# A change to a kernel

A Trainium2 kernel in raw Bass. Each change is traced through the code before it is run; then its result is given, and at the end why.

## The inputs

From the reference program:

~~~python
D_MODEL = 2048
BATCH = 1
SEQ = 256
DEPTH = 1
N_MIXERS = 2
EPS = 1e-6
ML_HEADS = 8
ML_DQK = 128
ML_DV = 256
ML_CHUNK = 64
GATE_CAP = 15.0
SW_HEADS = 32
SW_KV_HEADS = 4
SW_HEAD_DIM = 64
SW_WINDOW = 128
SW_BLOCK = 128
D_FF = 5632
CONV_WIDTH = 3
kernel_name = "hybrid_mlstm_swa_convffn_adaln"
_drawn_inputs = setup_inputs
def setup_inputs(seed: int = 0) -> dict:
    key = jax.random.key(seed)
    ks = jax.random.split(key, 24)
    D, F = D_MODEL, D_FF
    H = ML_HEADS
    ml_in = 2 * H * ML_DQK + 2 * H * ML_DV + 2 * H
    sw_in = (SW_HEADS + 2 * SW_KV_HEADS) * SW_HEAD_DIM
    def nrm(k, shape, scale):
        return jax.random.normal(k, shape, jnp.float32) * scale
    f_bias = jnp.linspace(3.0, 6.0, H, dtype=jnp.float32)
    gate_bias = jnp.concatenate([nrm(ks[4], (H,), 0.1), f_bias + nrm(ks[5], (H,), 0.1)])
    return {
        "x": nrm(ks[0], (BATCH, SEQ, D), 1.0),
        "c": nrm(ks[1], (BATCH, D), 1.0),
        "l0_w_mod": nrm(ks[2], (D, 6 * D), 0.5 * D ** -0.5),
        "l0_b_mod": nrm(ks[3], (6 * D,), 0.01),
        "l0_w_in": nrm(ks[6], (D, ml_in), D ** -0.5),
        "l0_gate_bias": gate_bias,
        "l0_h_norm": 1.0 + nrm(ks[7], (H * ML_DV,), 0.02),
        "l0_w_out": nrm(ks[8], (H * ML_DV, D), (H * ML_DV) ** -0.5),
        "l0_w_up": nrm(ks[9], (D, 2 * F), D ** -0.5),
        "l0_conv_w": nrm(ks[10], (CONV_WIDTH, 2 * F), CONV_WIDTH ** -0.5),
        "l0_conv_b": nrm(ks[11], (2 * F,), 0.01),
        "l0_w_down": nrm(ks[12], (F, D), F ** -0.5),
        "l1_w_mod": nrm(ks[13], (D, 6 * D), 0.5 * D ** -0.5),
        "l1_b_mod": nrm(ks[14], (6 * D,), 0.01),
        "l1_w_qkv": nrm(ks[15], (D, sw_in), D ** -0.5),
        "l1_q_norm": 1.0 + nrm(ks[16], (SW_HEAD_DIM,), 0.02),
        "l1_k_norm": 1.0 + nrm(ks[17], (SW_HEAD_DIM,), 0.02),
        "l1_sinks": nrm(ks[18], (SW_HEADS,), 1.0),
        "l1_w_out": nrm(ks[19], (SW_HEADS * SW_HEAD_DIM, D), (SW_HEADS * SW_HEAD_DIM) ** -0.5),
        "l1_w_up": nrm(ks[20], (D, 2 * F), D ** -0.5),
        "l1_conv_w": nrm(ks[21], (CONV_WIDTH, 2 * F), CONV_WIDTH ** -0.5),
        "l1_conv_b": nrm(ks[22], (2 * F,), 0.01),
        "l1_w_down": nrm(ks[23], (F, D), F ** -0.5),
    }
def setup_inputs(seed=0):
    import zlib
    import numpy as np
    out = dict(_drawn_inputs(seed))
    spreads = {}
    factors = {'l0_b_mod': 4.938, 'l0_h_norm': 78.974, 'l0_conv_b': 87.613}
    for name, (base, spread) in spreads.items():
        noise = np.random.default_rng([zlib.crc32(name.encode()), seed]).standard_normal(out[name].shape)
        drawn = base * np.exp(spread * noise) if base else spread * noise
        out[name] = __import__('jax').numpy.asarray(drawn.astype(out[name].dtype))
    for name, factor in factors.items():
        out[name] = (out[name] * factor).astype(out[name].dtype)
    return out
~~~

## The kernel

This version passes the check below. Parts that the changes do not touch are left out, as marked.

~~~python
import concourse.bass as bass
from concourse import mybir
from contextlib import ExitStack
def hybrid_mlstm_convffn_adaln_kernel(nc, x_d, c_d, w_mod, b_mod, w_in, gate_bias, h_norm, w_out,
                                      w_up, conv_w, conv_b, w_down, out_d):
    f32 = mybir.dt.float32
    f32r = mybir.dt.float32r
    ALU = mybir.AluOpType
    ACT = mybir.ActivationFunctionType
    ds = bass.ds
    P = 128
    SEQ, D = x_d.shape[1], x_d.shape[2]
    TB = SEQ // P
    KT = D // P
    H = gate_bias.shape[0] // 2
    DV = h_norm.shape[0] // H
    DK = (w_in.shape[1] - 2 * H * DV - 2 * H) // (2 * H)
    F = w_down.shape[0]
    FT = F // P
    COL_K, COL_V, COL_O, COL_G = H * DK, 2 * H * DK, 2 * H * DK + H * DV, 2 * H * DK + 2 * H * DV
    EPS, GATE_CAP = 1e-6, 15.0
    QUARTER = 512
# ... lines 23 to 25 left out
    K_FIRST = 6
    PAIRS = (K_FIRST // 2, (KT - K_FIRST) // 2)
    PASS = ([("V", j) for j in range(4)] + [("O", j) for j in range(4)]
# ... lines 29 to 31 left out
    STRIPS = len(PASS[0])
    V_PASS1 = STRIPS * PAIRS[0]
    V_VO = V_PASS1 + 4 * PAIRS[1]
    V_OUT = V_PASS1 + STRIPS * PAIRS[1]
# ... lines 36 to 50 left out
    SUMS_AT = (7, 11)
# ... lines 52 to 61 stand in the diff
    assert len(MOD_SLOT) == 3 * KT
    MOD_WIDE = 2 * KT
# ... lines 64 to 79 stand in the diff
            return ctx.enter_context(nc.semaphore(name))
        KB = 1024
        BASE = (nc.sbuf_base + 63) // 64 * 64
        def place(name, shape, offset, dt=f32):
            return nc.alloc_sbuf_tensor_at(name, shape, dt, offset=BASE + offset)
        raw = place("raw", [P, 4, UNIT], 0)
# ... lines 86 to 93 stand in the diff
        g_bc = place("g_bc", [P, D], 96 * KB)
        m_bc = [place(f"m_bc{h}", [P, SEQ], ROW_KB[h] * KB) for h in range(H)]
        x = place("x", [P, TB, D], 104 * KB)
        hm = place("hm", [P, KT, 2, SEQ], 120 * KB, f32r)
        hm_hi, hm_lo = hm[:, :, 0, :], hm[:, :, 1, :]
        hm_full = place("hm_full", [P, KT, 2, SEQ], 120 * KB)
        xnT = hm_full[:, :, 1, :]
# ... lines 101 to 138 left out
        ident = place("ident", [P, P], tail)
# ... lines 140 to 146 stand in the diff
        c_wide = place("c_wide", [P, KT // 4 + 1, P], V_END)
# ... lines 148 to 151 left out
        cT = place("cT", [P, KT], tail + 6144)
        hnT = place("hnT", [P, KT], tail + 6208)
        cvT = place("cvT", [P, 4 * 2 * FT], tail + 6272)
        scale_p = place("scale_p", [P, KT], tail + 7680)
        shift_p = place("shift_p", [P, KT], tail + 7744)
# ... lines 157 to 160 left out
        ps = ctx.enter_context(nc.psum_tensor("ps", [P, 8, 512], f32))
# ... lines 162 to 169 left out
        pool_step = sem("pool_step")
# ... lines 171 to 177 stand in the diff
        raw_done = sem("raw_done")
        w_hi_made = sem("w_hi_made")
        half_done = sem("half_done")
# ... lines 181 to 187 left out
        colsum_done = sem("colsum_done")
# ... lines 189 to 192 left out
        sc_made = sem("sc_made")
# ... lines 194 to 197 left out
        xT_ready = sem("xT_ready")
        xT_copied = sem("xT_copied")
# ... lines 200 to 203 left out
        hm_hi_made, hm_scaled, hm_made = sem("hm_hi_made"), sem("hm_scaled"), sem("hm_made")
# ... lines 205 to 215 left out
        rows_summed, rows_copied = sem("rows_summed"), sem("rows_copied")
# ... lines 217 to 234 left out
        SUM_BANK = (3, 0)
# ... lines 236 to 239 left out
        def mod_place(k):
# ... lines 241 to 250 left out
            return mod_raw[:, s, :], mod_in[s], K_THREE // 2 + turn + 1
        def raw_half(v):
# ... lines 253 to 269 stand in the diff
            behind = n == 1 and k >= 2
            c0 = (k - 2 if behind else k) * WIDE[n]
            return ps[:, SUM_BANK[n] + int(behind), c0:c0 + WIDE[n]]
# ... lines 273 to 285 left out
        def wait_from_1(engine, semaphore, count):
            if count > 0:
                engine.wait_ge(semaphore, count)
# ... lines 289 to 296 left out
        def _(sp):
# ... lines 298 to 322 left out
            def wait_m0(i):
                added, summed = m0_added(i)
                sp.wait_ge(m0_used, added)
                sp.wait_ge(m0_summed, summed)
            def load_m0(i):
# ... lines 328 to 330 left out
                if i == 15:
                    for j in range(2):
                        sp.dma_start(m0[:, i % 8, j * M0_COLS:(j + 1) * M0_COLS],
                                     w_mod[rows + j * P:rows + (j + 1) * P,
                                           MOD_ORDER[n]:MOD_ORDER[n] + M0_COLS])\
                          .then_inc(m0_last if j else m0_in[i % 8], 16)
                    return
# ... lines 338 to 360 stand in the diff
                    sp.wait_ge(raw_done, RAW0 + vh - 6 + 1)
                sp.dma_start(raw_half(vh)
                             .rearrange("p (k n) -> p k n", k=2),
                             w_in[2 * kp * P:2 * (kp + 1) * P, col:col + QUARTER]
                             .rearrange("(k p) n -> p k n", p=P)).then_inc(half_in[vh % 8], 16)
# ... lines 366 to 373 stand in the diff
                load(U_UP[n] + r, a_src(w_up, col), KT, plus)
            for t in range(TB):
# ... lines 376 to 391 stand in the diff
                load_due_mods(V_OUT + 2 * r)
                load_due_mods(V_OUT + 2 * r + 1)
                if r == 10:
                    sp.wait_ge(hT_ready, H)
                    for t in range(TB):
                        sp.dma_start(x[:, t, :], x_d[0, t * P:(t + 1) * P, :]).then_inc(x_in[t], 16)
# ... lines 398 to 445 left out
        def _(pool):
# ... lines 447 to 460 left out
            def clear_acc(n):
                nc.gpsimd.memset(acc[:, n % 2, :], 0.0).then_inc(acc_cleared, 1)
                pool.wait_ge(acc_cleared, n + 1)
                col = MOD_ORDER[n]
                pool.dma_start(acc[0:1, n % 2, :], b_mod[col:col + D].rearrange("(a n) -> a n", a=1))\
                    .then_inc(acc_ready[n % 2], 16)
            pool.wait_ge(sq_made, TB)
# ... lines 468 to 480 stand in the diff
                    hi = wg[:, n, j, :].rearrange("p (k h) -> p k h", h=H)
                    lo = wg[:, n, 2 + j, :].rearrange("p (k h) -> p k h", h=H)
# ... lines 483 to 488 stand in the diff
                nc.gpsimd.affine_select(out=own, in_=own, compare_op=ALU.is_ge, fill=0.0, base=0,
# ... lines 490 to 523 left out
            def add_y(i):
                for t in range(TB):
                    pool.wait_ge(y_scaled, 4 + 2 * i + t + 1)
                    part = x[:, t, ds(i * QUARTER, QUARTER)]
                    nc.gpsimd.tensor_tensor(part, part, y_tmp[:, t, :], ALU.add).then_inc(x_added, 1)
            for t in range(TB):
                pool.wait_ge(x_in[t], 32)
# ... lines 531 to 537 stand in the diff
            for n, tiles in enumerate(CHUNKS):
                with pool.Fori(0, tiles // 2) as i:
                    for k in range(2):
                        pair = F_TILE[n] + k
                        part = ds((2 * i + k) * SEQ, SEQ)
# ... lines 543 to 556 left out
        def _(act):
            def split_hi(v, plus=0):
                if v >= 2 * N_UNITS:
                    return
                if v < V_OUT:
                    act.wait_ge(half_in[v % 8], 16 * (v // 8 + 1))
                elif v % 2 == 0:
                    act.wait_ge(raw_in[v // 2 % 4], 16 * ((v - V_OUT) // 8 + 1) + 2 * plus)
                if v >= 2 * U_LAST:
                    act.wait_ge(raw_gated, 2 * (v - 2 * U_LAST) + 2)
                nc.scalar.activation(w_hi[:, v % 4, :], raw_half(v), ACT.Copy).then_inc(w_hi_made, 1)
# ... lines 568 to 573 left out
            def slot_hi(p):
                wait_from_1(act, half_done, p)
                split_hi(p + 3)
# ... lines 577 to 585 left out
            def normalise(n):
                act.wait_ge(rstd_made, n + 1)
                for t in range(TB):
                    nc.scalar.activation(xn0[:, t, :], x[:, t, :], ACT.Copy,
                                         scale=rstd[:, t:t + 1]).then_inc(xn_made, 1)
            def copy_xT0():
                for g in range(KT // 2):
                    act.wait_ge(xT_ready, g + 1)
                    nc.scalar.activation(xnT[:, 2 * g:2 * g + 2, :],
                                         ps[:, 4 + g % 4, :].rearrange("p (k t) -> p k t", k=2),
                                         ACT.Copy).then_inc(xT_copied, 1)
            def modulate_hi(n, first, last):
                for k in range(first, last):
# ... lines 599 to 604 stand in the diff
# ... lines 605 to 610 left out
            nc.scalar.activation(cT[:], ps[:, 0, 0:KT], ACT.Copy).then_inc(params_made, 1)
# ... lines 612 to 621 left out
            nc.scalar.activation(hnT[:], ps[:, 1, 0:KT], ACT.Copy).then_inc(params_made, 1)
            copy_xT0()
            def scale_shift(n, count, src, out, plus_one):
                act.wait_ge(colsum_done, count)
                if plus_one:
                    nc.scalar.activation(out, src, ACT.Copy, bias=1.0).then_inc(sc_made, 1)
                else:
# ... lines 629 to 643 stand in the diff
                             .then_inc(evac0, 1)
            def seed_strip(m):
                if m == STRIPS:
                    act.wait_ge(evac0, 2 * (STRIPS - 1))
                elif m == STRIPS + 1:
                    act.wait_ge(evac0, 2 * STRIPS)
# ... lines 650 to 654 left out
            def take_strip(m):
                for b in range(2):
                    nc.scalar.activation(strip_sums(1, m)[b], bank_heads(1, m, b), ACT.Copy)\
                             .then_inc(evac1, 1)
                if m + 2 < 2 * STRIPS:
                    seed_strip(m + 2)
# ... lines 661 to 690 left out
            def copy_kqT(s):
# ... lines 692 to 694 left out
                for b in range(2):
# ... lines 696 to 744 stand in the diff
                nc.scalar.activation(g_rows[n][:], ps[:, bank, :], ACT.Copy).then_inc(g_copied, 1)
# ... lines 746 to 807 left out
            for f in range(33):
# ... lines 809 to 814 left out
# ... lines 815 to 831 stand in the diff
                if f in (20, 23, 29):
                    take_z((20, 23, 29).index(f))
# ... lines 834 to 840 left out
            for k in range(KT):
                act.wait_ge(t_made, k + 1)
                nc.scalar.activation(hm_hi[:, k, :], xnT[:, k, :], ACT.Identity,
                                     bias=shift_p[:, k:k + 1]).then_inc(hm_hi_made, 1)
# ... lines 845 to 854 stand in the diff
            def take_y(n, q):
                if n:
                    act.wait_ge(y_seeded, 2 * (4 * (n - 1) + q) + 2)
                for t in range(TB):
                    nc.scalar.activation(y_acc[:, t, q * QUARTER:(q + 1) * QUARTER],
                                         ps[:, 2 * (q % 2) + t, :], ACT.Copy).then_inc(y_taken, 1)
# ... lines 861 to 946 left out
        def _(dve):
# ... lines 948 to 973 left out
            def add_m0(i):
# ... lines 975 to 978 left out
                part = acc[:, n, 0:M0_COLS]
                for j in m0_adds(i):
                    if i == 15 and j == 1:
                        dve.wait_ge(m0_last, 16)
                    wait_from_1(dve, m0_used, m0_added(i - 1)[0] + m0_adds(i).index(j))
# ... lines 984 to 995 stand in the diff
                for k in range(first, last):
                    dve.wait_ge(hm_hi_made, n * KT + k + 1)
                    nc.vector.tensor_scalar(xnT[:, k, :], xnT[:, k, :], scale_p[:, k:k + 1],
# ... lines 999 to 1007 stand in the diff
# ... lines 1008 to 1014 left out
            for j in range(KT // 4 + 1):
                rt = min(4 * j, KT - 2)
                nc.vector.tensor_scalar(c_wide[:, j, :], ones[:], cT[:, rt:rt + 1], None,
                                        ALU.mult).then_inc(c_wide_made, 1)
# ... lines 1019 to 1021 left out
# ... lines 1022 to 1028 stand in the diff
                if k == 0:
                    split_lo(0)
                dve.wait_ge(hm_scaled, k + 1)
                dve.wait_ge(hm_hi_made, k + 1)
                nc.vector.tensor_tensor(hm_lo[:, k, :], hm_first[:, k, :], hm_hi[:, k, :].bitcast(f32),
                                        ALU.subtract).then_inc(hm_made, 1)
            split_lo(1)
# ... lines 1036 to 1050 stand in the diff
                    nc.vector.tensor_tensor(g_sum[:], g_sum[:], ps[0:G_ROWS, 2, SEQ:2 * SEQ], ALU.add)\
# ... lines 1052 to 1055 left out
                if e == -1:
# ... lines 1057 to 1067 left out
                    dve.wait_ge(m_made, 1)
# ... lines 1069 to 1078 stand in the diff
                h = head_at(e, E_SCORES + 2)
# ... lines 1080 to 1195 left out
            def normalise(k):
                dve.wait_ge(z_made, k + 1)
                nc.vector.tensor_tensor(xnT[:, k, :], xnT[:, k, :], ps[:, 0, 0:SEQ], ALU.mult)\
# ... lines 1199 to 1211 stand in the diff
                if k >= 2:
# ... lines 1213 to 1282 left out
        def _(pe):
# ... lines 1284 to 1341 left out
            def first_in_half():
                bank = strip_banks(0)
                for part in range(3):
# ... lines 1345 to 1348 left out
                    for k in range(2):
# ... lines 1350 to 1354 left out
                        for t in range(TB):
                            rows = (hm_lo if part == 2 else hm_hi)[:, k, t * P:(t + 1) * P]
                            last = mm(ps[:, bank + t, :], rows, weights, start=(part == 0 and k == 0),
                                      stop=False, skip_group_check=True)
                last.then_inc(half_done, 1)
            def in_half(vh):
# ... lines 1361 to 1367 stand in the diff
                        pe.wait_ge(seeded, 2 * (m - STRIPS + 1))
# ... lines 1369 to 1383 stand in the diff
                        mm(out, s_hi, hi, start=(k == 0), stop=False, skip_group_check=True)
                        mm(out, s_hi, lo, start=False, stop=False, skip_group_check=True)
# ... lines 1386 to 1388 left out
                    if m % STRIPS == 0:
                        pe.wait_ge(hm_made, k + 1)
# ... lines 1391 to 1410 left out
            def tiled_sums(n, bank, starts, width):
                for j, c0 in enumerate(starts):
                    last = mm(ps[32 * j:32 * (j + 1), bank, 0:width], ones[:, 0:32],
                              acc[:, n % 2, c0:c0 + width], start=True, stop=True)
                return last
            def turn_rows(s, bank, width):
                pe.wait_ge(rows_copied, s + 1)
                for b in range(width // P):
# ... lines 1419 to 1429 stand in the diff
            def transpose_x0():
                pe.wait_ge(xn_made, TB)
                pe.wait_ge(params_made, 2)
                for g in range(KT // 2):
                    wait_from_1(pe, xT_copied, g - 3)
# ... lines 1435 to 1446 left out
            nc.tensor.transpose(ps[:, 1, 0:KT], hn_rows[:], ident[0:KT, 0:KT]).then_inc(params_T, 1)
# ... lines 1448 to 1454 stand in the diff
                              skip_group_check=True)
# ... lines 1456 to 1462 stand in the diff
                    if n == 1 and k == 1:
                        last.then_inc(pair_summed, 1)
                last.then_inc(colsum_done, 1)
# ... lines 1466 to 1479 left out
            def gate_sums(k0):
                if k0 == 0:
                    pe.wait_ge(wg_made, 8)
                    pe.wait_ge(hm_made, KT)
                    pe.wait_ge(params_made, 2)
                for k in range(k0, k0 + 2):
                    c0 = k // 4 * 4 * F_ROW0 + k % 4 * H
                    both = hm[:, k, :, :].rearrange("p a t -> p (a t)")
                    last = mm(ps[0:2 * F_ROW0 + G_ROWS, 2, :],
                              wg_cols[:, c0:c0 + 2 * F_ROW0 + G_ROWS], both,
                              start=(k == 0), stop=(k == KT - 1))
                if k0 == KT - 2:
                    last.then_inc(g_ready, 1)
# ... lines 1493 to 1515 stand in the diff
                            last = mm(ps[:, 3, c0:c0 + H], row[:, t * P:(t + 1) * P], ident[0:H, 0:H],
# ... lines 1517 to 1576 left out
            for r in range(16):
# ... lines 1578 to 1587 left out
                for half in range(2):
# ... lines 1589 to 1592 left out
                    if r == 4 and half == 0:
                        pe.wait_ge(mod_done, 2 + 2 * KT)
# ... lines 1595 to 1603 stand in the diff
# ... lines 1604 to 1637 left out
            def unit_half(c, r, k0):
# ... lines 1639 to 1644 left out
                last.then_inc(half_done, 1)
            act_hi3 = act_hi[:].rearrange("p (k t) -> p k t", k=16)
            act_lo3 = act_lo[:].rearrange("p (k t) -> p k t", k=16)
# ... lines 1648 to 1654 stand in the diff
            unit_half(7, 3, KT // 2)
            pe.wait_ge(up_made, 1)
            for n, tiles in enumerate(CHUNKS):
# ... lines 1658 to 1660 left out
                groups = tiles // 4
# ... lines 1662 to 1698 left out
~~~

## The check

Each version is built for the chip and then run in the instruction-level simulator with its race detector on. The run must end, and the outputs must be finite and agree with the reference within bounds. A version can fail by a data race, a semaphore race, a deadlock, NaN or inf, wrong values, a read of memory that it has not written, or a refusal by the build. The simulator fills memory that was never written with NaN and refuses most reads of bytes that still belong to an earlier tile.

## Change 1, to the kernel above

~~~diff
--- before.py
+++ after.py
@@ -52,10 +52,20 @@
     FIRST_HALVES = [2 * r for r in range(4)] + [2 * r + 1 for r in range(4)]
     C_SH1, C_SC1, C_G1, C_SH2, C_SC2, C_G2 = (D * n for n in range(6))
     MOD_ORDER = [C_SC1, C_SH1, C_G1, C_SC2, C_SH2, C_G2]
-    M0_COLS, M1_COLS = K_FIRST * P, (KT - K_FIRST) * P
-    WIDE = (85, 128)
+    K_RAMP, K_MORE = 4, 12
+    M0_COLS, MB_COLS = K_RAMP * P, (K_FIRST - K_RAMP) * P
+    M1_COLS = ((K_MORE - K_FIRST) * P, (KT - K_MORE) * P)
+    M1_FROM = (K_FIRST, K_MORE)
+    M1_GROUPS = ((3, 2 * P), (4, P))
+    M1_TILES = 4 * KT
+    WIDE = (P, P)
+    ORDER = [(m, kp) for m in range(3) for kp in range(2)] + [(m, 2) for m in range(3)] \
+        + [(m, kp) for m in range(3, STRIPS) for kp in range(PAIRS[0])] \
+        + [(STRIPS + m, 3 + kp) for m in range(2) for kp in range(3)] \
+        + [(STRIPS + m, 6 + kp) for m in range(2) for kp in range(2)] \
+        + [(m, kp) for m in range(STRIPS + 2, 2 * STRIPS) for kp in range(3, 8)]
     MODS_ALONE = 2 * KT
-    MOD_SLOT = [V_PASS1 + p for p in (5, 7, 8, 10, 12, 13, 15, 17, 18)] \
+    MOD_SLOT = [V_PASS1 + p for p in (8, 9, 10, 11, 12, 13, 15, 17, 18)] \
         + [V_VO + e for e in (0, 1, 3, 4, 6, 8, 9, 11, 13, 14, 16, 18, 19, 21, 23, 24, 26, 28, 29, 31, 33, 34,
                               36, 38)] \
         + [V_OUT + f for f in (2, 4, 5, 7, 9, 10, 12, 13, 15, 17, 19, 21, 23, 26, 28)]
@@ -64,16 +74,22 @@
     WIDE_LOADS = KT // 4
     V_SIX, K_THREE = 48, 6
     MOD_USES = K_THREE // 2 + (MOD_WIDE - K_THREE + 1) // 3
-    MOD_LOAD = [V_PASS1 + 5, V_PASS1 + 6] + [max(V_PASS1 + 6, p + 11) for p in MOD_SLOT[:K_THREE]] \
+    MOD_LOAD = [V_PASS1 + 9, V_PASS1 + 9] + [max(V_PASS1 + 9, p + 11) for p in MOD_SLOT[:K_THREE]] \
         + [V_SIX + 7] + [p + 10 for p in MOD_SLOT[K_THREE:MOD_WIDE - 3]] \
         + [p + 11 for p in MOD_SLOT[MOD_WIDE - 2:MOD_WIDE]] \
         + [V_OUT + 11, V_OUT + 11] + [max(V_OUT + 11, p + 11) for p in MOD_SLOT[MOD_WIDE:-4]]
     E_SCORES, E_PV, E_HT, E_HEAD = 6, 10, 14, 5
     E_GSUM = 14
-    GROUP = 3 * P
-    GATES_AT = [V_PASS1 + 7 + n for n in range(KT // 2)]
+    GROUP = 2 * P
+    ROW_WIDTH = (2 * P, 2 * P, P, P, QUARTER)
+    ROWS_SUMMED = (18, 31, V_PASS1, V_PASS1 + 5)
+    ROWS_TURNED = (20, 32, V_PASS1 + 2, V_PASS1 + 5)
+    ROWS_COPIED = (19, 32, V_PASS1 + 1, V_PASS1 + 6)
+    SCALES_TAKEN = (21, 33, V_PASS1 + 3, V_PASS1 + 6)
+    MODULATED = (34, 35, V_PASS1, V_PASS1 + 6, V_PASS1 + 7)
+    GATES_AT = [V_PASS1 + n for n in (10, 10, 11, 12, 12, 13, 14, 14)]
     ROW_KB = (96, 97, 98, 99, 100, 102, 111, 112)
-    KQ_TURN = [PAIRS[1] * (s + 1) + 1 for s in range(4)]
+    KQ_TURN = [9] + [PAIRS[1] * (s + 1) + 1 for s in range(1, 4)]
     KQ_COPY = [r + 2 for r in KQ_TURN]
     with ExitStack() as ctx:
         def sem(name):
@@ -86,8 +102,8 @@
         mod_third = place("mod_third", [P, UNIT], 24 * KB)
         mod_raw = place("mod_raw", [P, 2, UNIT], 32 * KB)
         m0 = place("m0", [P, 8, 2 * M0_COLS], 0)
-        m1 = [place(f"m1_{s}", [P, M1_COLS], (104 if s < 3 else 32) * KB + 4 * M1_COLS * (s % 3))
-              for s in range(6)]
+        m1 = [place(f"m1_{s}", [P, M1_COLS[0]], 104 * KB + 4 * M1_COLS[0] * s) for s in range(5)]
+        m0b = place("m0b", [P, 4, 4 * MB_COLS], 152 * KB)
         w_hi = place("w_hi", [P, 4, HALF], 48 * KB, f32r)
         w_lo = place("w_lo", [P, 4, HALF], 64 * KB, f32r)
         acc = place("acc", [P, 2, D], 80 * KB)
@@ -140,7 +156,7 @@
         ones = place("ones", [P, P], tail + 512)
         wg = place("wg", [P, 4, 4, 4 * H], tail + 2 * KB, f32r)
         first_rows = place("first_rows", [P, GROUP], tail + 2 * KB)
-        sum_rows = [first_rows, first_rows, place("sc2_rows", [P, QUARTER], 189 * KB)]
+        sum_rows = [first_rows] * 4 + [place("sc2_rows", [P, QUARTER], 189 * KB)]
         g_rows = [place("g1_rows", [P, QUARTER], 116 * KB), place("g2_rows", [P, QUARTER], 32 * KB)]
         hm_first = place("hm_first", [P, 2, SEQ], tail + 2 * KB)
         still = place("still", [P, 2 * P], tail + KB)
@@ -171,7 +187,9 @@
         m0_in = [sem(f"m0_in{s}") for s in range(8)]
         m0_last = sem("m0_last")
         m0_used, m0_summed = sem("m0_used"), sem("m0_summed")
-        m1_in = [sem(f"m1_in{s}") for s in range(6)]
+        m0b_in = [sem(f"m0b_in{s}") for s in range(4)]
+        m0b_used = sem("m0b_used")
+        m1_in = [sem(f"m1_in{s}") for s in range(5)]
         m1_used = sem("m1_used")
         half_in = [sem(f"half_in{s}") for s in range(8)]
         raw_in = [sem(f"raw_in{s}") for s in range(4)]
@@ -253,17 +271,22 @@
             s = (v - V_SIX) % 6 if V_SIX <= v < V_OUT else v % 8
             return raw[:, s // 2, (s % 2) * HALF:(s % 2 + 1) * HALF]
         def strip_of(vh):
-            n = int(vh >= V_PASS1)
-            m, kp = divmod(vh - n * V_PASS1, PAIRS[n])
-            return n, n * STRIPS + m, n * PAIRS[0] + kp
+            m, kp = ORDER[vh]
+            return int(vh >= V_PASS1), m, kp
+        def m1_due(p):
+            if p <= 30:
+                return max(0, min(2 * KT, 4 * (p - 5) // 3))
+            return min(M1_TILES, 2 * KT + 3 * (p - 30))
+        def m1_ahead(vh):
+            return min(M1_TILES, (10 * (vh - 6)) // 7 if vh <= 28 else 2 * KT + (15 * (vh - 28)) // 7)
         def last_parts(q, t):
             return [(0, SEQ), (SEQ, QUARTER)] if (q, t) == (3, 1) else [(0, QUARTER)]
         def strip_banks(m):
-            return 4 + 2 * (m % 2)
+            return 2 if m == 2 else 4 + 2 * (m % 2)
         def first_sums(n):
             if n == 0:
-                return ps[:, SUM_BANK[0], 0:K_FIRST * WIDE[0]].rearrange("p (k c) -> p k c", c=WIDE[0])[:, :, 0]
-            return ps[:, SUM_BANK[1] + 1, :].rearrange("p (k c) -> p k c", c=WIDE[1])[:, 0:K_FIRST - 2, 0]
+                return ps[:, SUM_BANK[0], 0:K_RAMP * WIDE[0]].rearrange("p (k c) -> p k c", c=WIDE[0])[:, :, 0]
+            return ps[:, SUM_BANK[1] + 1, :].rearrange("p (k c) -> p k c", c=WIDE[1])[:, 0:K_RAMP - 2, 0]
         def shift_pair():
             return ps[:, SUM_BANK[1], 0:2 * WIDE[1]].rearrange("p (k c) -> p k c", c=WIDE[1])[:, :, 0]
         def first_sum(n, k):
@@ -338,23 +361,31 @@
                 sp.dma_start(m0[:, i % 8, :].rearrange("p (j n) -> p j n", j=2),
                              w_mod[rows:rows + 2 * P, MOD_ORDER[n]:MOD_ORDER[n] + M0_COLS]
                              .rearrange("(j p) n -> p j n", p=P)).then_inc(m0_in[i % 8], 16)
+            def load_m0b(i):
+                n, rows = i // 4, 4 * (i % 4) * P
+                if i < 4:
+                    sp.wait_ge(xT_ready, KT // 2)
+                else:
+                    sp.wait_ge(m0b_used, 4 * (i - 3))
+                col = MOD_ORDER[n] + M0_COLS
+                sp.dma_start(m0b[:, i % 4, :].rearrange("p (j n) -> p j n", j=4),
+                             w_mod[rows:rows + 4 * P, col:col + MB_COLS].rearrange("(j p) n -> p j n", p=P))\
+                  .then_inc(m0b_in[i % 4], 16)
             def load_m1(i):
-                n, rows = i // KT, (i % KT) * P
-                if i < 3:
+                b, n, rows = i // (2 * KT), i // KT % 2, (i % KT) * P
+                if i < 5:
                     sp.wait_ge(xn_made, TB)
-                elif i < 6:
-                    wait_m0((14, 14, 15)[i - 3])
                 else:
-                    sp.wait_ge(m1_used, i - 5)
-                col = MOD_ORDER[n] + M0_COLS
-                sp.dma_start(m1[i % 6][:], w_mod[rows:rows + P, col:col + M1_COLS])\
-                  .then_inc(m1_in[i % 6], 16)
+                    sp.wait_ge(m1_used, i - 4)
+                col = MOD_ORDER[n] + M1_FROM[b] * P
+                sp.dma_start(m1[i % 5][:, 0:M1_COLS[b]], w_mod[rows:rows + P, col:col + M1_COLS[b]])\
+                  .then_inc(m1_in[i % 5], 16)
             def load_half(vh):
                 n, m, kp = strip_of(vh)
                 kind, j = PASS[n][m - n * STRIPS]
                 col = STRIP_COL[kind] + QUARTER * j
                 if vh < 8:
-                    wait_m0((8, 9, 9, 10, 11, 11, 12, 13)[vh])
+                    wait_m0(8 + vh)
                 elif vh < V_SIX + 6:
                     sp.wait_ge(raw_done, RAW0 + vh - 8 + 1)
                 else:
@@ -366,8 +397,6 @@
             def load_due_mods(vh):
                 for k in range(3 * KT):
                     if MOD_LOAD[k] == vh:
-                        if k < 2:
-                            sp.wait_ge(m1_used, 2 * KT)
                         load_mod(MODS_ALONE + k, k % KT, MOD_ORDER[2 + k // KT])
             def load_up(n, i, r, plus=0):
                 col = 2 * P * i + P * (F_TILE[n] + r // 2) + (F if r % 2 else 0)
@@ -376,16 +405,15 @@
                 sp.dma_start(x[:, t, :], x_d[0, t * P:(t + 1) * P, :]).then_inc(x_in[t], 16)
             for i in range(16):
                 load_m0(i)
-            for vh in range(6):
+            load_half(0)
+            for vh in range(1, 9):
                 load_half(vh)
-            for i in range(2 * KT - 2):
-                load_m1(i)
-                load_half(6 + i)
-            for i in range(2 * KT - 2, 2 * KT):
-                load_m1(i)
-            for i in range(2 * KT - 2, 2 * KT):
-                load_half(6 + i)
-            for vh in range(6 + 2 * KT, V_OUT):
+                load_m0b(vh - 1)
+            issued = 0
+            for vh in range(9, V_OUT):
+                while issued < m1_ahead(vh):
+                    load_m1(issued)
+                    issued += 1
                 load_due_mods(vh)
                 load_half(vh)
             for r in range(16):
@@ -468,13 +496,12 @@
             nc.gpsimd.tensor_scalar(ms, ss, 1.0 / D, EPS, ALU.mult, ALU.add).then_inc(ms_made, 1)
             pool.wait_ge(ms_made, 1)
             nc.gpsimd.tensor_tensor(rstd, ms, minus_half, ALU.pow).then_inc(rstd_made, 1)
-            pool.wait_ge(colsum_done, 3)
-            clear_acc(2)
-            pool.wait_ge(colsum_done, 4)
-            clear_acc(3)
             pool.dma_start(wg_raw[:], w_in[:, COL_G:COL_G + 2 * H].rearrange("(k p) n -> p k n", p=P))\
                 .then_inc(wg_in, 16)
             pool.wait_ge(wg_in, 16)
+            pool.wait_ge(colsum_done, 6)
+            clear_acc(2)
+            pool.wait_ge(colsum_done, 7)
             for n in range(4):
                 for j in range(2):
                     src = wg_raw[:, 4 * n:4 * n + 4, j * H:(j + 1) * H]
@@ -483,6 +510,7 @@
                     nc.gpsimd.tensor_copy(hi, src).then_inc(wg_hi_made, 1)
                     pool.wait_ge(wg_hi_made, 2 * n + j + 1)
                     nc.gpsimd.tensor_tensor(lo, src, hi.bitcast(f32), ALU.subtract).then_inc(wg_made, 1)
+            clear_acc(3)
             def mask(h):
                 pool.wait_ge(exp_made, 2 * h + 2)
                 own = weights[:].rearrange("p (b t) -> p b t", b=3)[:, 0:3:2, :]
@@ -531,7 +559,7 @@
             nc.gpsimd.memset(ss_quarter[:, :, 4], EPS).then_inc(eps_set, 1)
             with pool.Fori(0, 3) as i:
                 add_y(i)
-            pool.wait_ge(colsum_done, 5)
+            pool.wait_ge(colsum_done, 8)
             clear_acc(5)
             pool.wait_ge(ss_summed, 1)
             nc.gpsimd.tensor_tensor(rstd, ms, minus_half, ALU.pow).then_inc(rstd_made, 1)
@@ -599,6 +627,11 @@
                     nc.scalar.activation(hm_hi[:, k, :], xnT[:, k, :], ACT.Identity,
                                          bias=shift_p[:, k:k + 1], scale=scale_p[:, k:k + 1])\
                              .then_inc(hm_hi_made, 1)
+            def modulate_full(first, last):
+                for k in range(first, last):
+                    nc.scalar.activation(xnT[:, k, :], xnT[:, k, :], ACT.Identity,
+                                         bias=shift_p[:, k:k + 1], scale=scale_p[:, k:k + 1])\
+                             .then_inc(hm_scaled, 1)
             nc.scalar.preload_act_table(ACT.Silu)
             act.dma_start(c_rows[:], c_d[0, :].rearrange("(k p) -> k p", p=P)).then_inc(c_in, 16)
             act.dma_start(hn_rows[:], h_norm.rearrange("(k p) -> k p", p=P)).then_inc(hn_in, 16)
@@ -629,15 +662,16 @@
                     nc.scalar.activation(out, src, ACT.Copy).then_inc(sc_made, 1)
             def copy_rows(s, bank):
                 act.wait_ge(rows_summed, s + 1)
-                nc.scalar.activation(sum_rows[s][:], ps[:, bank, 0:(GROUP, GROUP, QUARTER)[s]], ACT.Copy)\
+                nc.scalar.activation(sum_rows[s][:], ps[:, bank, 0:ROW_WIDTH[s]], ACT.Copy)\
                          .then_inc(rows_copied, 1)
             def turned(bank, width, groups):
                 return ps[:, bank, :].rearrange("p (b j r) -> p j b r", j=4, r=32)[:, 0:groups, 0:width // P, 0]
-            def later_scale_shift(n, count, bank, out, plus_one):
-                last_tile = 2 * P + 3 * 32
-                scale_shift(n, count, ps[:, bank, last_tile:last_tile + 1], out[:, KT - 1:KT], plus_one)
-                scale_shift(n, count, turned(bank, GROUP, 3),
-                            out[:, K_FIRST:KT - 1].rearrange("p (j b) -> p j b", j=3), plus_one)
+            def later_scale_shift(s):
+                (groups, width), first, n = M1_GROUPS[s // 2], M1_FROM[s // 2], s % 2
+                out = (scale_p, shift_p)[n]
+                scale_shift(n, 4 + s, turned(1, width, groups),
+                            out[:, first:first + groups * width // P].rearrange("p (j b) -> p j b", j=groups),
+                            n == 0)
             def store_strip(m):
                 for b in range(2):
                     nc.scalar.activation(strip_sums(0, m)[b], bank_heads(0, m, b), ACT.Copy)\
@@ -696,49 +730,59 @@
                     nc.scalar.activation(kq[:, f + 2 * b:f + 2 * b + 2, :],
                                          ps[:, b, :].rearrange("p (f t) -> p f t", f=2), ACT.Copy)\
                              .then_inc(kqT_copied, 1)
-            scale_shift(0, 1, first_sums(0), scale_p[:, 0:K_FIRST], True)
+            scale_shift(0, 1, first_sums(0), scale_p[:, 0:K_RAMP], True)
             split_hi(0)
             act.wait_ge(sc_made, 1)
             act.wait_ge(pair_taken, 1)
-            act.wait_ge(xT_copied, K_FIRST // 2)
-            for g in range(K_FIRST // 2):
+            act.wait_ge(xT_copied, K_RAMP // 2)
+            for g in range(K_RAMP // 2):
                 modulate_hi(0, 2 * g, 2 * g + 2)
                 if g == 0:
-                    scale_shift(1, 2, first_sums(1), shift_p[:, 2:K_FIRST], False)
+                    scale_shift(1, 2, first_sums(1), shift_p[:, 2:K_RAMP], False)
                     act.wait_ge(sc_made, 2)
-                if g < 2:
-                    split_hi(g + 1)
+                split_hi(g + 1)
             act.wait_ge(xT_copied, KT // 2)
+            def modulate_later(k):
+                modulate_hi(0, k, k + 2)
+                modulate_full(k, k + 2)
+            def scales_and_shifts(p):
+                if p == K_FIRST:
+                    for n, out in ((0, scale_p), (1, shift_p)):
+                        scale_shift(n, 3, ps[:, n, 0:2 * P].rearrange("p (k c) -> p k c", c=P)[:, :, 0],
+                                    out[:, K_RAMP:K_FIRST], n == 0)
+                    act.wait_ge(sc_made, 4)
+                    modulate_hi(0, K_RAMP, K_FIRST)
+                if p in ROWS_COPIED:
+                    copy_rows(ROWS_COPIED.index(p), 0)
+                if p in SCALES_TAKEN:
+                    later_scale_shift(SCALES_TAKEN.index(p))
+                if p in MODULATED:
+                    act.wait_ge(sc_made, 6 if p < SCALES_TAKEN[3] else 8)
+                    modulate_later(K_FIRST + 2 * MODULATED.index(p))
             for p in range(V_PASS1):
                 wait_from_1(act, half_done, p)
+                scales_and_shifts(p)
                 if p == V_PASS1 - PAIRS[0]:
                     store_strip(STRIPS - 2)
                     seed_strip(STRIPS)
                 split_hi(p + 3)
-                if p and p % PAIRS[0] == 0 and p < V_PASS1 - PAIRS[0]:
+                if 7 <= p < 10:
+                    store_strip(p - 7)
+                elif p > 9 and p % PAIRS[0] == 0 and p < V_PASS1 - PAIRS[0]:
                     store_strip(p // PAIRS[0] - 1)
-                if p == 25:
-                    act.wait_ge(hm_made, 2)
-                    copy_rows(0, SUM_BANK[0])
-                if p == 28:
-                    later_scale_shift(0, 3, 2, scale_p, True)
-                if p == V_PASS1 - 1:
-                    copy_rows(1, SUM_BANK[1])
-                    later_scale_shift(1, 4, 1, shift_p, False)
-                    act.wait_ge(sc_made, 6)
-                    modulate_hi(0, K_FIRST, K_FIRST + 4)
             for p in range(V_PASS1, V_VO):
-                slot_hi(p)
+                wait_from_1(act, half_done, p)
+                scales_and_shifts(p)
+                split_hi(p + 3)
                 if p == V_PASS1:
                     store_strip(STRIPS - 1)
                     seed_strip(STRIPS + 1)
-                elif (p - V_PASS1) % PAIRS[1] == 0:
+                elif p == V_PASS1 + 8:
+                    take_strip(STRIPS)
+                elif p > V_PASS1 + 8 and (p - V_PASS1) % PAIRS[1] == 0:
                     take_strip(STRIPS + (p - V_PASS1) // PAIRS[1] - 1)
                 if p - V_PASS1 in KQ_COPY:
                     copy_kqT(KQ_COPY.index(p - V_PASS1))
-                k = K_FIRST + 4 + 2 * (p - V_PASS1)
-                if k < KT:
-                    modulate_hi(0, k, k + 2)
                 gates(p - V_VO)
             def copy_gate(n, bank):
                 act.wait_ge(g_summed, n + 1)
@@ -815,17 +859,17 @@
                 if f == 32:
                     squares(3, 1)
                     take_z(3)
-                    scale_shift(4, 7, ps[:, 1, 0:SUMS_AT[1]], shift_p[:, 0:SUMS_AT[1]], False)
-                    act.wait_ge(sc_made, 8)
+                    scale_shift(4, 10, ps[:, 1, 0:SUMS_AT[1]], shift_p[:, 0:SUMS_AT[1]], False)
+                    act.wait_ge(sc_made, 10)
                 if f == 0:
                     take_strip(2 * STRIPS - 1)
                 attend(V_OUT + f - V_VO)
                 if f == 13:
-                    scale_shift(3, 5, turned(1, QUARTER, 4), scale_p[:].rearrange("p (j b) -> p j b", j=4), True)
-                    act.wait_ge(sc_made, 7)
+                    scale_shift(3, 8, turned(1, QUARTER, 4), scale_p[:].rearrange("p (j b) -> p j b", j=4), True)
+                    act.wait_ge(sc_made, 9)
                 if f == 9:
                     act.wait_ge(scores_made, H)
-                    copy_rows(2, 1)
+                    copy_rows(4, 1)
                 if f in (17, 19, 27):
                     for t in range(TB):
                         squares((17, 19, 27).index(f), t)
@@ -845,10 +889,10 @@
                 if k in (8, 9):
                     first_hi(k - 4)
                 if k == 7:
-                    scale_shift(4, 8, ps[:, 7, 0:KT - SUMS_AT[1]], shift_p[:, SUMS_AT[1]:KT], False)
+                    scale_shift(4, 11, ps[:, 7, 0:KT - SUMS_AT[1]], shift_p[:, SUMS_AT[1]:KT], False)
                     act.wait_ge(params_T, 3)
                     nc.scalar.activation(cvT[:], ps[:, 6, 0:4 * 2 * FT], ACT.Copy).then_inc(params_made, 1)
-                    act.wait_ge(sc_made, 9)
+                    act.wait_ge(sc_made, 11)
                     act.wait_ge(params_made, 3)
             first_hi(6)
             first_hi(7)
@@ -984,12 +1028,22 @@
                     nc.vector.scalar_tensor_tensor(out=part, in0=m0[:, i % 8, j * M0_COLS:(j + 1) * M0_COLS],
                                                    scalar=cT[:, rt + j:rt + j + 1], in1=part,
                                                    op0=ALU.mult, op1=ALU.add).then_inc(m0_used, 1)
+            def add_m0b(i):
+                n = i // 4
+                part = acc[:, n, M0_COLS:M0_COLS + MB_COLS]
+                dve.wait_ge(m0b_in[i % 4], 16 * (n + 1))
+                for j in range(4):
+                    rt = 4 * (i % 4) + j
+                    wait_from_1(dve, m0b_used, 4 * i + j)
+                    nc.vector.scalar_tensor_tensor(out=part, in0=m0b[:, i % 4, j * MB_COLS:(j + 1) * MB_COLS],
+                                                   scalar=cT[:, rt:rt + 1], in1=part,
+                                                   op0=ALU.mult, op1=ALU.add).then_inc(m0b_used, 1)
             def add_m1(i):
-                n = i // KT
-                dve.wait_ge(m1_in[i % 6], 16 * (i // 6 + 1))
+                b, n = i // (2 * KT), i // KT % 2
+                dve.wait_ge(m1_in[i % 5], 16 * (i // 5 + 1))
                 wait_from_1(dve, m1_used, i)
-                part = acc[:, n, M0_COLS:D]
-                nc.vector.scalar_tensor_tensor(out=part, in0=m1[i % 6][:],
+                part = acc[:, n, M1_FROM[b] * P:M1_FROM[b] * P + M1_COLS[b]]
+                nc.vector.scalar_tensor_tensor(out=part, in0=m1[i % 5][:, 0:M1_COLS[b]],
                                                scalar=cT[:, i % KT:i % KT + 1], in1=part,
                                                op0=ALU.mult, op1=ALU.add).then_inc(m1_used, 1)
             def modulate_lo(n, first, last):
@@ -999,9 +1053,10 @@
                                             shift_p[:, k:k + 1], ALU.mult, ALU.add)\
                              .then_inc(hm_scaled, 1)
                     dve.wait_ge(hm_scaled, n * KT + k + 1)
-                    nc.vector.tensor_tensor(hm_lo[:, k, :], xnT[:, k, :],
-                                            hm_hi[:, k, :].bitcast(f32), ALU.subtract)\
-                             .then_inc(hm_made, 1)
+                    low_part(k)
+            def low_part(k):
+                nc.vector.tensor_tensor(hm_lo[:, k, :], xnT[:, k, :], hm_hi[:, k, :].bitcast(f32), ALU.subtract)\
+                         .then_inc(hm_made, 1)
             for n in range(2):
                 nc.vector.memset(acc[:, n, :], 0.0).then_inc(acc_cleared, 1)
             nc.vector.memset(gate_b15, 0.0).then_inc(gb_scaled, 1)
@@ -1022,7 +1077,7 @@
             nc.vector.tensor_copy(shift_p[:, 0:2], shift_pair()).then_inc(pair_taken, 1)
             dve.wait_ge(sc_made, 1)
             dve.wait_ge(pair_taken, 1)
-            dve.wait_ge(xT_copied, K_FIRST // 2)
+            dve.wait_ge(xT_copied, K_RAMP // 2)
             for k in range(2):
                 nc.vector.tensor_scalar(hm_first[:, k, :], xnT[:, k, :], scale_p[:, k:k + 1],
                                         shift_p[:, k:k + 1], ALU.mult, ALU.add).then_inc(hm_scaled, 1)
@@ -1036,15 +1091,24 @@
             dve.wait_ge(sc_made, 2)
             modulate_lo(0, 2, 4)
             split_lo(2)
-            modulate_lo(0, 4, K_FIRST)
             dve.wait_ge(xT_copied, KT // 2)
+            def adds_and_low_parts(p):
+                if p == K_FIRST:
+                    dve.wait_ge(sc_made, 4)
+                    modulate_lo(0, K_RAMP, K_FIRST)
+                if p in MODULATED:
+                    k = K_FIRST + 2 * MODULATED.index(p)
+                    for j in range(2):
+                        dve.wait_ge(hm_scaled, k + j + 1)
+                        low_part(k + j)
             for p in range(V_PASS1):
+                adds_and_low_parts(p)
                 split_lo(p + 3)
-                if 1 <= p <= 2 * KT:
-                    add_m1(p - 1)
-                if p == V_PASS1 - 1:
-                    dve.wait_ge(sc_made, 6)
-                    modulate_lo(0, K_FIRST, K_FIRST + 4)
+                for i in range(8):
+                    if (0, 0, 1, 2, 2, 3, 3, 4)[i] == p:
+                        add_m0b(i)
+                for i in range(m1_due(p - 1), m1_due(p)):
+                    add_m1(i)
             def gates(e):
                 if e == -4:
                     dve.wait_ge(g_low, 1)
@@ -1069,10 +1133,10 @@
                     nc.vector.tensor_tensor(neg_m[:], neg_b[:], m_row[:], ALU.subtract)\
                              .then_inc(nm_made, 1)
             for p in range(V_PASS1, V_VO):
+                adds_and_low_parts(p)
                 split_lo(p + 3)
-                k = K_FIRST + 4 + 2 * (p - V_PASS1)
-                if k < KT:
-                    modulate_lo(0, k, k + 2)
+                for i in range(m1_due(p - 1), m1_due(p)):
+                    add_m1(i)
                 gates(p - V_VO)
                 add_due_mods(p)
             def attend(e):
@@ -1199,13 +1263,13 @@
                          .then_inc(t_made, 1)
             def shift_lo(k):
                 if k == SUMS_AT[1]:
-                    dve.wait_ge(sc_made, 9)
+                    dve.wait_ge(sc_made, 11)
                 dve.wait_ge(hm_hi_made, KT + k + 1)
                 nc.vector.scalar_tensor_tensor(out=hm_lo[:, k, :], in0=xnT[:, k, :],
                                                scalar=shift_p[:, k:k + 1], in1=hm_hi[:, k, :].bitcast(f32),
                                                op0=ALU.add, op1=ALU.subtract).then_inc(hm_made, 1)
             dve.wait_ge(rstd_row, 1)
-            dve.wait_ge(sc_made, 8)
+            dve.wait_ge(sc_made, 10)
             for k in range(KT + 2):
                 if k < KT:
                     normalise(k)
@@ -1361,7 +1425,7 @@
                 n, m, kp = strip_of(vh)
                 bank = strip_banks(m)
                 first, final = (0, 2 * PAIRS[0] - 1) if n == 0 else (2 * PAIRS[0], KT - 1)
-                if 2 * kp == first and m >= 2:
+                if 2 * kp == first and m >= 3:
                     if n == 0:
                         pe.wait_ge(evac0, 2 * (m - 1))
                     else:
@@ -1369,15 +1433,11 @@
                 pe.wait_ge(raw_done, RAW0 + vh + 1)
                 for i in range(2):
                     k = 2 * kp + i
-                    if vh == V_PASS1 - 1 and i == 1:
-                        later_sums(1)
                     if m % STRIPS == 0:
                         pe.wait_ge(hm_hi_made, k + 1)
                     hi = w_hi[:, vh % 4, i * QUARTER:(i + 1) * QUARTER]
                     lo = w_lo[:, vh % 4, i * QUARTER:(i + 1) * QUARTER]
                     for t in range(TB):
-                        if vh == V_PASS1 - 1 and (i, t) == (1, 1):
-                            turn_rows(1, 1, GROUP)
                         out = ps[:, bank + t, :]
                         s_hi = hm_hi[:, k, t * P:(t + 1) * P]
                         s_lo = hm_lo[:, k, t * P:(t + 1) * P]
@@ -1419,11 +1479,27 @@
                     last = nc.tensor.transpose(ps[:, bank, b * P:(b + 1) * P],
                                                sum_rows[s][:, b * P:(b + 1) * P], ident[:])
                 last.then_inc(colsum_done, 1)
-            def later_sums(n):
-                pe.wait_ge(m1_used, (n + 1) * KT)
-                pe.wait_ge(sc_made, 2)
-                tiled_sums(n, SUM_BANK[n], [k * P for k in (K_FIRST, K_FIRST + 3, K_FIRST + 6, KT - 3)],
-                           GROUP).then_inc(rows_summed, 1)
+            def later_sums(s):
+                (groups, width), first = M1_GROUPS[s // 2], M1_FROM[s // 2]
+                pe.wait_ge(m1_used, (s + 1) * KT)
+                pe.wait_ge(sc_made, 4 + s)
+                tiled_sums(s % 2, 0, [first * P + width * j for j in range(groups)], width)\
+                    .then_inc(rows_summed, 1)
+            def ramp_sums():
+                pe.wait_ge(m0b_used, 2 * KT)
+                for n in range(2):
+                    for k in range(2):
+                        c0 = M0_COLS + k * P
+                        last = mm(ps[:, n, k * P:(k + 1) * P], acc[:, n, c0:c0 + P], ones[:], start=True, stop=True)
+                last.then_inc(colsum_done, 1)
+            def sums_behind(p):
+                if p == K_FIRST - 1:
+                    ramp_sums()
+                if p in ROWS_SUMMED:
+                    later_sums(ROWS_SUMMED.index(p))
+                if p in ROWS_TURNED:
+                    s = ROWS_TURNED.index(p)
+                    turn_rows(s, 1, ROW_WIDTH[s])
             def keep_clock(n, bank):
                 for _ in range(n):
                     mm(ps[:, bank, 0:2 * P], still[:, 0:P], still[:], start=True, stop=True)
@@ -1448,7 +1524,7 @@
             def sum_m0(i):
                 n, rt = i // 8, 2 * (i % 8)
                 pe.wait_ge(m0_in[i % 8], 16 * (n + 1))
-                for k in range(K_FIRST):
+                for k in range(K_RAMP):
                     last = mm(first_sum(n, k), m0[:, i % 8, k * P:(k + 1) * P],
                               c_wide[:, (rt + 2) // 4, 0:WIDE[n]],
                               start=(rt == 0 and k in ((0,), (0, 2))[n]), stop=False,
@@ -1456,7 +1532,7 @@
                 last.then_inc(m0_summed, 1)
             def add_first_sums(n):
                 pe.wait_ge(m0_used, m0_added(8 * n + 7)[0])
-                for k in range(K_FIRST):
+                for k in range(K_RAMP):
                     last = mm(first_sum(n, k),
                               acc[:, n % 2, k * P:(k + 1) * P], ones[:, 0:WIDE[n]], start=False, stop=True,
                               skip_group_check=True)
@@ -1493,23 +1569,22 @@
             wg_cols = wg[:].rearrange("p n a c -> p (n a c)")
             for p in range(V_PASS1):
                 first_in_half() if p == 0 else in_half(p)
-                if p == 24:
-                    later_sums(0)
-                elif p == 26:
-                    turn_rows(0, 2, GROUP)
+                sums_behind(p)
             for p in range(V_PASS1, V_VO):
                 in_half(p)
+                sums_behind(p)
                 if p - V_PASS1 in KQ_TURN:
                     if p - V_PASS1 == KQ_TURN[0]:
-                        pe.wait_ge(sc_made, 6)
+                        pe.wait_ge(sc_made, 8)
                     transpose_kq(KQ_TURN.index(p - V_PASS1))
-                if p in GATES_AT:
-                    gate_sums(2 * GATES_AT.index(p))
+                for n, place_of in enumerate(GATES_AT):
+                    if place_of == p:
+                        gate_sums(2 * n)
             def attend(e):
                 if e == 2:
                     pe.wait_ge(em_made, 1)
                     pe.wait_ge(a_made, 1)
-                    pe.wait_ge(sc_made, 6)
+                    pe.wait_ge(sc_made, 8)
                     for j, row in ((0, a_row), (1, em_row)):
                         for t in range(TB):
                             c0 = (2 * j + t) * H
@@ -1595,9 +1670,9 @@
                         pe.wait_ge(probs_made, H)
                         tiled_sums(3, 1, [j * QUARTER for j in range(4)], QUARTER).then_inc(rows_summed, 1)
                     elif r == 5 and half == 0:
-                        turn_rows(2, 1, QUARTER)
+                        turn_rows(4, 1, QUARTER)
             pe.wait_ge(mod_done, 2 + 3 * KT)
-            pe.wait_ge(sc_made, 7)
+            pe.wait_ge(sc_made, 9)
             wide_sums(4, 1, 0, 0, SUMS_AT[0])
             transpose_quarter(3)
             wide_sums(4, 1, SUMS_AT[0], *SUMS_AT)
@@ -1648,7 +1723,7 @@
             two_units(0, 0)
             pe.wait_ge(params_made, 3)
             unit_half(2, 2, 0)
-            pe.wait_ge(sc_made, 9)
+            pe.wait_ge(sc_made, 11)
             unit_half(3, 3, 0)
             two_units(4, KT // 2)
             unit_half(6, 2, KT // 2)
~~~

### Trace

1. The hunks, in the diff's order.
   - Constants: K_RAMP=4, K_MORE=12, ORDER, WIDE=(128,128), MOD_SLOT, MOD_LOAD and the row and modulation timetables; `GATES_AT` and `KQ_TURN` shift.
   - SBUF: `m0` shrinks; `m1` becomes five 3 KiB slots at 104 KiB; `m0b` is new at 152 KiB; `first_rows` narrows and serves four row sets.
   - Semaphores: `m0b_in`, `m0b_used`, five `m1_in`.
   - Helpers: `strip_of` reads ORDER; `m1_due`, `m1_ahead` new; `strip_banks(2)` is 2.
   - SP: `load_m0b`, new `load_m1`, waits `wait_m0(8 + vh)`, interleaved loading loop.
   - Pool: colsum counts 6, 7, 8; `wg` made between two clears.
   - ACT: `modulate_full`, `later_scale_shift(s)`, `scales_and_shifts(p)`, strip stores at 7, 8, 9, `sc_made` renumbered.
   - DVE: `add_m0b`, `add_m1` in four groups, `low_part`, adds by `m1_due`.
   - PE: `later_sums(s)`, `ramp_sums`, `sums_behind`, gate places, raised `sc_made` waits.

2. Sizes. STRIPS=12, V_PASS1=36, V_VO=56, V_OUT=96. ORDER has 6+3+27=36 entries for pass 0, then 6+4+50=60, so 96 in all. Strip 0 gets kp 0,1 at vh 0,1 and kp 2 at vh 6; strip 1 ends at vh 7, strip 2 at vh 8; strip 3 takes vh 9 to 11. The indexing closes.

3. Does a half overwrite a live `m0` slot? Each slot is 2*512*4=4096 bytes, the same as a raw half. `wait_m0(8 + vh)` asks for the last user of slot vh. Closed.

4. Does `m1` overlap a live tensor? 5*3072=15360 bytes from 104 KiB end at 119 KiB, inside `x` (104 to 120 KiB). The first five loads wait `xn_made` at TB, after both normalising reads of `x`. Closed for `x`. `m0b` covers 152 to 168 KiB, and its first loads wait for `xT_ready` at 8; its other tenants' placement is left out.

5. Is bank 3 free when strip 2 writes banks 2,3 at vh=4? ACT reads bank 3 in `scale_shift(0, 1, ...)` before its `sc_made` 1. `modulate_hi` follows that, and PE half 0 waits for `hm_hi_made`; half 4 is later on PE. Its k=0 matmuls have start set. Strip 3 at vh=9 waits `evac0` 4, given by ACT's stores at p=7 and 8, whose `half_done` waits cover halves 6 and 7. Closed.

6. Sums. `ramp_sums` after half 5 waits `m0b_used` 32 (8 loads of 4 adds, done by DVE slot 4), increments `colsum_done` to 3; ACT at p=6 takes counts 3 and 4 of `sc_made`. `later_sums(0)` waits for 4 before reusing bank 0, and `later_sums(1)` waits for 5 before bank 1 is turned again. At p=41 PE sums and turns set 3, waiting `rows_copied` 4; ACT p=42 needs `half_done` 42, already given by half 41, and `rows_summed` 4, given by the sums ahead of the turn. That one does not cycle.

7. Modulation. Places 34, 35, 36, 42, 43 give k=6..15. PE needs k=6 at vh 36 and k=12 at vh 42; ACT slot 42 waits for halves 0..41 only. `take_strip(12)` at 44 follows half 43, and `take_strip(13)` at 46 follows half 45. Closed.

8. The SP interleave: can the `m1` loads block a half that DVE needs before it can add? In iteration vh SP runs `while issued < m1_ahead(vh): load_m1(issued)` and only then `load_half(vh)`. `load_m1(i)` for i≥5 runs `sp.wait_ge(m1_used, i - 4)`. DVE in slot p runs `split_lo(p + 3)` before `for i in range(m1_due(p - 1), m1_due(p)): add_m1(i)`. So half vh is needed when `m1_used` has only reached `m1_due(vh - 4)`. The condition is m1_due(vh-4) ≥ m1_ahead(vh)-5.
   - vh=9: ahead 30//7=4, no wait on use.
   - vh=13: ahead 10, need 5; due(9)=16//3=5. Met exactly.
   - vh=16: ahead 14, need 9; due(12)=28//3=9. Met.
   - vh=18: ahead 120//7=17, need 12; due(14)=12. Met.
   - vh=19: ahead 130//7=18, need 13; due(15)=40//3=13. Met.
   - vh=20: ahead 140//7=20, need 15; due(16)=44//3=14. Not met.

9. The vh=20 case followed. SP has 18 loads issued. `load_m1(18)` waits for 14, satisfied by the adds through slot 16. `load_m1(19)` waits for 15. The fifteenth add is `add_m1(14)`, in `range(m1_due(16), m1_due(17))` = range(14, 16), in DVE slot 17, after `split_lo(20)`. Half 20 is loaded only by `load_half(20)`, behind `load_m1(19)` on SP. ACT slot 17 runs `split_hi(20)`, whose line is `act.wait_ge(half_in[v % 8], 16 * (v // 8 + 1))`, half_in[4] at 48; only halves 4 and 12 have arrived, so it holds 32.

10. Could DVE pass `split_lo(20)` anyway? Its body is left out, but it makes the low part of half 20 from the raw half and from `w_hi`, and neither exists without half 20. `w_hi_made` cannot reach 21 while ACT stands. The only other printed place that calls `add_m1` is the DVE loop from slot `V_PASS1` on, later on DVE, and no other printed place increments `m1_used`. PE continues through half 19, including `later_sums(0)` at p=18, which asks `m1_used` 16: already unreachable, so PE stops there too. The cycle is SP on `m1_used` 15, DVE on half 20, half 20 on SP. It depends on counts alone, not on timing.

11. Remaining places: the same shortfall would recur at several later `vh`, among them vh=28 (ahead 31, need 26, due(24)=25). Counts of `colsum_done` 8, 10, 11 and `sc_made` 9, 10, 11 agree with four later sets plus the ramp. No race or bad operand was found on the path before vh=20.

12. Forecast: the certain fault is the circular wait at `load_m1(19)`, met in pass 0 on every schedule, before any output is written. The run should hang.

Verdict before the run: it deadlocks (chance of passing: 4 in 100).

### Result

The version was refused by the build.

~~~text
AssertionError: activation free size mismatch: AP[0] has 256 elements per partition, AP[1] has 128 elements per partition
  line 584, in hybrid_mlstm_convffn_adaln_kernel: @block.scalar
  line 775, in _: scales_and_shifts(p)
  line 756, in scales_and_shifts: copy_rows(ROWS_COPIED.index(p), 0)
  line 665, in copy_rows: nc.scalar.activation(sum_rows[s][:], ps[:, bank, 0:ROW_WIDTH[s]], ACT.Copy)\
~~~

## Trying a fix

The build refused the copy in `copy_rows`, reached through `scales_and_shifts(p)`: one operand has 256 elements per partition, the other 128. `first_rows` is `GROUP` = 2 * P = 256 wide and serves four sets, but `ROW_WIDTH[2]` and `ROW_WIDTH[3]` are P = 128. The old copy was equally wide on both sides; the new `first_rows`, shared by sets of different widths and written whole through `sum_rows[s][:]`, set the mismatch off. The destination must stop at `ROW_WIDTH[s]`, which is also all that `turn_rows` reads; widening the source would copy sums that do not belong to the set. Steps 8 to 10 found a second fault, hidden by the refusal: `load_m1(19)` waits for 15 uses while DVE has made 14 and needs half 20. `m1_ahead` must stay within five slots of the uses due before that half, at every `vh`.

~~~diff
--- before.py
+++ after.py
@@ -279,5 +279,5 @@
             return min(M1_TILES, 2 * KT + 3 * (p - 30))
         def m1_ahead(vh):
-            return min(M1_TILES, (10 * (vh - 6)) // 7 if vh <= 28 else 2 * KT + (15 * (vh - 28)) // 7)
+            return min(M1_TILES, m1_due(vh - 4) + 5)
         def last_parts(q, t):
             return [(0, SEQ), (SEQ, QUARTER)] if (q, t) == (3, 1) else [(0, QUARTER)]
@@ -663,5 +663,5 @@
             def copy_rows(s, bank):
                 act.wait_ge(rows_summed, s + 1)
-                nc.scalar.activation(sum_rows[s][:], ps[:, bank, 0:ROW_WIDTH[s]], ACT.Copy)\
+                nc.scalar.activation(sum_rows[s][:, 0:ROW_WIDTH[s]], ps[:, bank, 0:ROW_WIDTH[s]], ACT.Copy)\
                          .then_inc(rows_copied, 1)
             def turned(bank, width, groups):
~~~

Both sides of each row copy now have the set's width. For half `vh`, the last tile issued waits for at most `m1_due(vh - 4)` uses, which DVE makes before `split_lo(vh)`, so the circular wait is gone; all 64 tiles are issued by `vh` = 43, before the first loads of the later modulations at 45. The remaining risk lies in left-out placements, such as what shares 152 to 168 KiB with `m0b`, and in races that the refusal hid. Chance of passing: 77 in 100.

The patched version passed the check.

The run confirms that the patched version builds and passes; it was not run on a chip. The narrowed destination cures the refusal. The circular wait is removed by arithmetic, but no run had the old `m1_ahead` line with the copy mended, so that hunk is not proven. At `vh` = 20 it asks SP for 19 tiles where the old line asked for 20. The printed row copies show no other place to mend.

## Why change 1 failed

The rule comes from the message: an activation's output and input must have equal free sizes. It decides at p = V_PASS1 + 1 = 37, where `ROWS_COPIED.index(p)` is 2. The old kernel had `GROUP = 3 * P` and widths `(GROUP, GROUP, QUARTER)`, each equal to its tile, which protected the same form. The build refuses the version, so no program exists and nothing reaches a chip.

The trace in hindsight. Step 6 was incomplete. It followed the semaphores of row sets 0, 1 and 3, and never compared operand widths. Step 11 reported no bad operand on the path before vh=20; that is true as far as it goes, but the search ended there and the bad operand stands in ACT slot 37. Step 1 had noted that `first_rows` "serves four row sets", yet no step checked the whole-tile slice against each set. Setting `GROUP = 2 * P` beside the third entry of `ROW_WIDTH`, P, would have shown the mismatch.

Step 12 was false as a forecast of the result: it expected a hang in the run, but a refusal while the instructions are being created precedes any run. The cycle of SP and DVE in steps 8 to 10 recounts correctly, though no run showed it. Step 10 was false in one detail: PE would not continue through half 19. `sums_behind(18)` runs after half 18 and before half 19, and its `later_sums(0)` waits for `m1_used` 16 while only 14 adds have been made, so PE would stop after half 18. The cycle does not depend on this. The patched version does not have that shortfall at vh=20: `m1_due(16) + 5` is 19, so the last tile issued is 18, and it waits for 14 uses, which DVE has made.

To carry over. When a change makes one staging tile serve row sets of different widths, put each set's width into every instruction that names the whole tile with `[:]` and compare the free sizes of output and input. Do this before ranking a run-time fault, since the build checks it first.
